# Gate projections (beta and decay) computed from the raw residual rows in fp32 and packed by token quarter into one PSUM bank

A Trainium2 kernel in Tile, reviewed for correctness before it was run.

## The reference

~~~python
import math
import jax, jax.numpy as jnp
from jax import lax
import numpy as np
D_MODEL = 1024
BATCH = 1
SEQ = 1024
DEPTH = 2
N_META = 16
CHUNK = 64
N_PAD = (-N_META) % CHUNK
DN_HEADS = 4
DN_HEAD_DIM = 128
DN_WIDTH = DN_HEADS * DN_HEAD_DIM
SC_GROUPS = 4
SC_WIDTH = D_MODEL - DN_WIDTH
MIX_WIDTH = DN_WIDTH + SC_WIDTH
DN_CONV = 3
SC_CONV = 3
D_FF = ((-(-8 * D_MODEL // 3) + 255) // 256) * 256
RMS_EPS = 1e-6
L2_EPS = 1e-6
IN_SIZES = (3 * DN_WIDTH, DN_WIDTH, 2 * DN_HEADS, 2 * DN_HEADS, SC_WIDTH, SC_WIDTH, SC_WIDTH)
IN_WIDTH = 4 * DN_WIDTH + 4 * DN_HEADS + 3 * SC_WIDTH
kernel_name = "hymba_gdn_shortconv_encoder"
def rmsnorm(x, w):
    xf = x.astype(jnp.float32)
    y = xf * lax.rsqrt(jnp.mean(xf * xf, axis=-1, keepdims=True) + RMS_EPS)
    return (y * w.astype(jnp.float32)).astype(x.dtype)
def l2norm(x):
    xf = x.astype(jnp.float32)
    return xf * lax.rsqrt(jnp.sum(xf * xf, axis=-1, keepdims=True) + L2_EPS)
def depthwise_conv_centred(x, w):
    K, C = w.shape
    return lax.conv_general_dilated(
        x, w.astype(x.dtype)[:, None, :], window_strides=(1,),
        padding=[(K // 2, K // 2)], dimension_numbers=('NWC', 'WIO', 'NWC'),
        feature_group_count=C)
def chunk_gated_delta_rule(q, k, v, g, beta):
    Bsz, T, H, Dk = q.shape
    Dv = v.shape[-1]
    N = T // CHUNK
    def to_chunks(t):
        return jnp.swapaxes(t.reshape((Bsz, N, CHUNK) + t.shape[2:]), 2, 3)
    q = to_chunks(q) * (Dk ** -0.5)
    k = to_chunks(k)
    v = to_chunks(v)
    g = to_chunks(g)
    beta = to_chunks(beta)
    G = jnp.cumsum(g, axis=-1)
    incl = jnp.tril(jnp.ones((CHUNK, CHUNK), dtype=bool))
    strict = jnp.tril(jnp.ones((CHUNK, CHUNK), dtype=bool), -1)
    decay_mat = jnp.exp(jnp.where(incl, G[..., :, None] - G[..., None, :], -jnp.inf))
    kb = k * beta[..., None]
    vb = v * beta[..., None]
    M = jnp.where(strict, jnp.einsum('bnhid,bnhjd->bnhij', kb, k) * decay_mat, 0.0)
    A = M + jnp.eye(CHUNK, dtype=M.dtype)
    u = lax.linalg.triangular_solve(A, vb, left_side=True, lower=True, unit_diagonal=True)
    w = lax.linalg.triangular_solve(A, kb * jnp.exp(G)[..., None], left_side=True, lower=True,
                                    unit_diagonal=True)
    attn = jnp.einsum('bnhid,bnhjd->bnhij', q, k) * decay_mat
    q_dec = q * jnp.exp(G)[..., None]
    k_dec = k * jnp.exp(G[..., -1:] - G)[..., None]
    g_last = jnp.exp(G[..., -1])
    def step(S, inp):
        u_c, w_c, qd_c, kd_c, a_c, gl_c = inp
        v_new = u_c - jnp.einsum('bhcd,bhde->bhce', w_c, S)
        o = jnp.einsum('bhcd,bhde->bhce', qd_c, S) + jnp.einsum('bhij,bhje->bhie', a_c, v_new)
        S = S * gl_c[..., None, None] + jnp.einsum('bhcd,bhce->bhde', kd_c, v_new)
        return S, o
    S0 = jnp.zeros((Bsz, H, Dk, Dv), jnp.float32)
    xs = tuple(jnp.moveaxis(t, 1, 0) for t in (u, w, q_dec, k_dec, attn, g_last))
    _, o = lax.scan(step, S0, xs)
    o = jnp.transpose(o, (1, 0, 3, 2, 4))
    return o.reshape(Bsz, T, H, Dv)
def hybrid_mixer(h, w_in, conv_qkv_w, a_log, dt_bias, dn_norm_w, sc_conv_w, w_out):
    Bsz, L, _ = h.shape
    proj = h @ w_in.astype(h.dtype)
    idx = list(np.cumsum(IN_SIZES)[:-1])
    qkv, z, b_raw, a_raw, sc_b, sc_c, sc_h = jnp.split(proj, idx, axis=-1)
    qkv = jax.nn.silu(depthwise_conv_centred(qkv, conv_qkv_w))
    q, k, v = jnp.split(qkv, 3, axis=-1)
    q = l2norm(q.reshape(Bsz, L, DN_HEADS, DN_HEAD_DIM))
    k = l2norm(k.reshape(Bsz, L, DN_HEADS, DN_HEAD_DIM))
    v = v.reshape(Bsz, L, DN_HEADS, DN_HEAD_DIM).astype(jnp.float32)
    beta = jax.nn.sigmoid(b_raw.astype(jnp.float32)).reshape(Bsz, L, 2, DN_HEADS)
    g = -jnp.exp(a_log.astype(jnp.float32)) * jax.nn.softplus(
        a_raw.astype(jnp.float32).reshape(Bsz, L, 2, DN_HEADS) + dt_bias.astype(jnp.float32))
    def lpad(t):
        return jnp.pad(t, ((0, 0), (N_PAD, 0)) + ((0, 0),) * (t.ndim - 2))
    def flip(t):
        return jnp.flip(t, axis=1)
    qp, kp, vp, gp, bp = lpad(q), lpad(k), lpad(v), lpad(g), lpad(beta)
    o_fwd = chunk_gated_delta_rule(qp, kp, vp, gp[:, :, 0], bp[:, :, 0])
    o_bwd = flip(chunk_gated_delta_rule(flip(qp), flip(kp), flip(vp),
                                        flip(gp[:, :, 1]), flip(bp[:, :, 1])))
    o = (o_fwd + o_bwd)[:, N_PAD:]
    o = o * lax.rsqrt(jnp.mean(o * o, axis=-1, keepdims=True) + RMS_EPS)
    zf = z.astype(jnp.float32).reshape(Bsz, L, DN_HEADS, DN_HEAD_DIM)
    o = (o * dn_norm_w.astype(jnp.float32) * jax.nn.silu(zf)).reshape(Bsz, L, DN_WIDTH)
    o = o.astype(h.dtype)
    y_sc = sc_b * depthwise_conv_centred(sc_c * sc_h, sc_conv_w)
    mix = jnp.concatenate([o, y_sc], axis=-1)
    return mix @ w_out.astype(h.dtype)
def swiglu(h, w_gate_up, w_down):
    gate, up = jnp.split(h @ w_gate_up.astype(h.dtype), 2, axis=-1)
    return (jax.nn.silu(gate) * up) @ w_down.astype(h.dtype)
def setup_inputs(seed: int = 0) -> dict:
    key = jax.random.key(seed)
    ks = jax.random.split(key, 16)
    f32 = jnp.float32
    x = jax.random.normal(ks[0], (BATCH, SEQ, D_MODEL), f32)
    meta_tokens = jax.random.normal(ks[1], (N_META, D_MODEL), f32)
    norm1_w = 1.0 + 0.01 * jax.random.normal(ks[2], (DEPTH, D_MODEL), f32)
    w_in = jax.random.normal(ks[3], (DEPTH, D_MODEL, IN_WIDTH), f32) * D_MODEL ** -0.5
    conv_qkv_w = jax.random.normal(ks[4], (DEPTH, DN_CONV, 3 * DN_WIDTH), f32) * DN_CONV ** -0.5
    a_log = jnp.log(jax.random.uniform(ks[5], (DEPTH, 2, DN_HEADS), f32, minval=1.0, maxval=16.0))
    dt = jnp.exp(jax.random.uniform(ks[6], (DEPTH, 2, DN_HEADS), f32,
                                    minval=math.log(1e-3), maxval=math.log(1e-1)))
    dt_bias = dt + jnp.log(-jnp.expm1(-dt))
    dn_norm_w = 1.0 + 0.01 * jax.random.normal(ks[7], (DEPTH, DN_HEAD_DIM), f32)
    sc_conv_w = jax.random.normal(ks[8], (DEPTH, SC_CONV, SC_WIDTH), f32) * SC_CONV ** -0.5
    w_out = jax.random.normal(ks[9], (DEPTH, MIX_WIDTH, D_MODEL), f32) * MIX_WIDTH ** -0.5
    norm2_w = 1.0 + 0.01 * jax.random.normal(ks[10], (DEPTH, D_MODEL), f32)
    w_gate_up = jax.random.normal(ks[11], (DEPTH, D_MODEL, 2 * D_FF), f32) * D_MODEL ** -0.5
    w_down = jax.random.normal(ks[12], (DEPTH, D_FF, D_MODEL), f32) * D_FF ** -0.5
    final_norm_w = 1.0 + 0.01 * jax.random.normal(ks[13], (D_MODEL,), f32)
    return {"x": x, "meta_tokens": meta_tokens, "norm1_w": norm1_w, "w_in": w_in,
            "conv_qkv_w": conv_qkv_w, "a_log": a_log, "dt_bias": dt_bias,
            "dn_norm_w": dn_norm_w, "sc_conv_w": sc_conv_w, "w_out": w_out,
            "norm2_w": norm2_w, "w_gate_up": w_gate_up, "w_down": w_down,
            "final_norm_w": final_norm_w}
def reference(x, meta_tokens, norm1_w, w_in, conv_qkv_w, a_log, dt_bias, dn_norm_w,
              sc_conv_w, w_out, norm2_w, w_gate_up, w_down, final_norm_w):
    Bsz = x.shape[0]
    meta = jnp.broadcast_to(meta_tokens.astype(x.dtype)[None], (Bsz, N_META, D_MODEL))
    h = jnp.concatenate([meta, x], axis=1)
    for l in range(DEPTH):
        h = h + hybrid_mixer(rmsnorm(h, norm1_w[l]), w_in[l], conv_qkv_w[l], a_log[l],
                             dt_bias[l], dn_norm_w[l], sc_conv_w[l], w_out[l])
        h = h + swiglu(rmsnorm(h, norm2_w[l]), w_gate_up[l], w_down[l])
    h = rmsnorm(h, final_norm_w)
    return h[:, N_META:]
_drawn_inputs = setup_inputs
def setup_inputs(seed=0):
    import zlib
    import numpy as np
    out = dict(_drawn_inputs(seed))
    spreads = {}
    factors = {'meta_tokens': 2.865,
     'norm1_w': 3.116,
     'dn_norm_w': 8.0,
     'norm2_w': 6.153,
     'final_norm_w': 5.486}
    for name, (base, spread) in spreads.items():
        noise = np.random.default_rng([zlib.crc32(name.encode()), seed]).standard_normal(out[name].shape)
        drawn = base * np.exp(spread * noise) if base else spread * noise
        out[name] = __import__('jax').numpy.asarray(drawn.astype(out[name].dtype))
    for name, factor in factors.items():
        out[name] = (out[name] * factor).astype(out[name].dtype)
    return out
~~~

## The kernel before

This version passed the check below.

Parts that the change does not touch are left out, as marked.

~~~python
from contextlib import ExitStack
import concourse.bass as bass
import concourse.tile as tile
from concourse import mybir
from concourse._compat import with_exitstack
F32 = mybir.dt.float32
F32R = mybir.dt.float32r
BF16 = mybir.dt.bfloat16
AF = mybir.ActivationFunctionType
ALU = mybir.AluOpType
DEPTH = 2
D = 1024
KT = 8
NMETA = 16
L = 1040
H = 4
HD = 128
FT = 22
EPS = 1e-6
WK = 4
BIG = 1e30
C_ID, C_UT, C_LT, C_NF, C_NB, C_SEL, C_SEL2, C_MISC = 0, 128, 256, 384, 512, 640, 656, 672
C_W = 673
P_L = 65
P_N1, P_N2, P_CV, P_SC, P_DN = 0, 8, 16, 52, 64
P_W = 2 * P_L + 8
FULL = [(0, 348), (348, 694), (694, 1040)]
TAIL = [(16, 528), (528, 1040)]
LATE = [(14, 356), (356, 698), (698, 1040)]
NP = FT // 2
BLOCKS = (3, 3, 3, 2)
@with_exitstack
def trunk(ctx: ExitStack, tc: tile.TileContext, xT, w_in, w_ba, w_out, w_gu, w_dn,
          par_d, alog_d, dtb_d, cst_d, eye_d, out):
    nc = tc.nc
    sb = ctx.enter_context(tc.tile_pool(name="sb", bufs=1))
    wp = ctx.enter_context(tc.tile_pool(name="wp", bufs=3))
    dram = ctx.enter_context(tc.tile_pool(name="dram", bufs=1, space=bass.MemoryType.DRAM))
    psp = ctx.enter_context(tc.tile_pool(name="psp", bufs=2, space=bass.MemoryType.PSUM))
# ... lines 40 to 43 left out
    def big(tag, dt=F32):
        return sb.tile([128, 4, L], dt, tag=tag, name=nm(tag))
    def row(tag, dt=F32, bufs=1):
        return sb.tile([128, L], dt, tag=tag, bufs=bufs, name=nm(tag))
    def t2k(tag):
        return sb.tile([128, 4, 128], F32, tag="ck2", bufs=5, name=nm(tag))
    def c4k(tag="c"):
        return sb.tile([128, L], F32, tag="c", bufs=2, name=nm(tag))
    def bank(tag):
        return psp.tile([128, 512], F32, tag=tag, bufs={"acc": 3, "a": 1, "f": 2, "b": 2}[tag], name=nm("p" + tag))
    def pa():
        return bank("a")
    turn = [0]
    def pacc():
        return bank("acc")
    def pwide():
# ... lines 60 to 65 left out
    def after(ins, prev):
        if prev is not None:
            tc.add_manual_dep(ins.ins, prev.ins.name, dep, reason="order")
# ... lines 69 to 80 left out
    par = sb.tile([128, P_W], F32, name="par")
    dma(par, par_d)
    ones = sb.tile([128, 128], F32, name="ones")
    nc.vector.memset(ones, 1.0)
    epsc = sb.tile([128, 1], F32, name="epsc")
# ... lines 86 to 92 left out
    def wsplit(src, hi, lo, raw=None):
        kk = src.shape[1]
        if raw is None:
            raw = wp.tile([128, WK, 128], F32, tag="raw", bufs=2, name=nm("raw"))
# ... lines 97 to 99 left out
    def wload(src, nk):
        res = []
        step = min(nk, WK)
        for k0 in range(0, nk, step):
            kk = min(step, nk - k0)
            hi = wp.tile([128, WK, 128], F32R, tag="whi", name=nm("whi"))
            lo = wp.tile([128, WK, 128], F32R, tag="wlo", name=nm("wlo"))
# ... lines 107 to 110 left out
    def dense_by_halves(ws, xs, chunks, evac, tags):
        banks = [bank(t) for t in tags]
        K = len(xs)
# ... lines 114 to 126 left out
    def dense(ws, xs, chunks, evac, pool=None):
        for (n0, n1) in chunks:
            n = n1 - n0
            ps = (pool or pacc)()
            K = len(xs)
# ... lines 132 to 153 left out
    def split_scaled(h, wcol, xh, xl):
        act(out=xh, in_=h, func=AF.Copy, scale=wcol)
        return stt(out=xl, in0=h, scalar=wcol, in1=xh.bitcast(F32), op0=ALU.mult, op1=ALU.subtract)
    def add_sq(h, ss, first, add=nc.vector.tensor_tensor, dve=False, prev=None):
        if first:
            after(act(out=ss, in_=h, func=AF.Square), prev)
# ... lines 160 to 168 left out
    def final_scale(parts):
        nt = sum(t.shape[1] for t in parts[0]) // 128
        ps = bank("a")
        for j in range(nt):
            for i, ts_ in enumerate(parts):
                t = ts_[j // 2][:, 128 * (j % 2):128 * (j % 2) + 128]
                mm(ps[:, j:j + 1], t, ones[:, 0:1], start=(i == 0), stop=(i == len(parts) - 1))
        r = sb.tile([128, 4], F32, tag="st", bufs=2, name=nm("rt"))[:, 0:nt]
        act(out=r, in_=ps[:, 0:nt], func=AF.Sqrt, scale=1.0 / D, bias=cols["eps"])
        nc.vector.reciprocal(out=r, in_=r)
        dg = t2k("dg")[:, 0:nt, :]
        spread[0] = tt(out=dg, in0=ident.unsqueeze(1).to_broadcast([128, nt, 128]), in1=r.unsqueeze(2).to_broadcast([128, nt, 128]), op=ALU.mult)
        bc = bank("b")
        for j in range(nt):
            mm(bc[:, 128 * j:128 * j + 128], ones, dg[:, j, :], start=True, stop=True)
        return bc[:, 0:128 * nt]
    def finish_bc(ss, n0, n1, dst, ps=None):
        e = (n1 - n0) // 4
        sums = ps is None
        ps = bank("a") if sums else ps
        for j in range(4 if sums else 0):
            mm(ps[32 * j:32 * j + 32, 0:e], ones[:, 0:32], ss[:, n0 + e * j:n0 + e * j + e], start=True, stop=True, skip_group_check=True)
        r = c4k("r")[:, 0:e]
        act(out=r, in_=ps[:, 0:e], func=AF.Sqrt, scale=1.0 / D, bias=cols["eps"])
        nc.vector.reciprocal(out=r, in_=r)
        dma(dst[:, 0:e], r.rearrange("(a b) c -> a b c", b=32)[:, 0, :])
        if 4 * e == L:
# ... lines 196 to 198 left out
    S = [(("a0", "a1", "a2"), "a3"), (("b0", "b1", "b2"), "b3")]
    def new_x(tags):
        (t0, t1, t2), r = tags
        A, B, C = big(t0, F32R), big(t1, F32R), big(t2, F32R)
        R = [row(r, F32R, 3) for _ in range(3)] + [row(r + "f", F32R)]
        return [(A[:, k, :], B[:, k, :]) for k in range(4)] + [(C[:, k, :], R[k]) for k in range(4)]
    x = new_x(S[0])
    h0 = [big(S[1][0][0]), big(S[1][0][1])]
    ss = row("rstd")
    hv = [h0[m // 4][:, m % 4, :] for m in range(KT)]
    lasts = []
    pre = {}
    for m in range(KT):
        cs = FULL if m == 0 else [(0, L)]
        for (n0, n1) in cs:
            dma(hv[m][:, n0:n1], xT[m][:, n0:n1])
            if n0 == 0 and m == 0:
                pre[4] = wload(w_in[0, 4], KT)
        for (n0, n1) in cs:
            lasts.append(split_scaled(hv[m][:, n0:n1], par[:, P_N1 + m:P_N1 + m + 1], x[m][0][:, n0:n1], x[m][1][:, n0:n1]))
        if m == 3:
            pre[5] = wload(w_in[0, 5], KT)
    fps = []
    def first_sums(m0):
        if m0 == 0:
            fps.append(bank("b"))
        for m in range(m0, m0 + 4):
            sq = c4k("sq")
            act(out=sq, in_=hv[m], func=AF.Square)
            for j in range(4):
                mm(fps[0][32 * j:32 * j + 32, 0:260], ones[:, 0:32], sq[:, 260 * j:260 * j + 260], start=(m == 0), stop=(m == KT - 1), skip_group_check=True)
        if m0 == 4:
            finish_bc(ss, 0, L, dram.tile([4, 260], F32, name=nm("rsd")), fps[0])
    jobs.extend([None, lambda: first_sums(0), lambda: first_sums(4)])
    ident = sb.tile([128, 128], F32, name="ident")
    utri = sb.tile([128, 128], F32, name="utri")
    ltri = sb.tile([128, 128], F32, name="ltri")
    sel = sb.tile([128, 36], F32, name="sel")
    misc = sb.tile([128, 1], F32, name="misc")
    dma(ident, cst_d[:, C_ID:C_ID + 128])
    dma(utri, cst_d[:, C_UT:C_UT + 128])
    dma(ltri, cst_d[:, C_LT:C_LT + 128])
    nc.vector.memset(sel, 0.0)
    nc.vector.memset(sel[:, 3:4], 1.0)
    dma(misc, cst_d[:, C_MISC:C_MISC + 1])
    mask16 = misc[:, 0:1]
    cols["eps"] = epsc
    alog = sb.tile([128, 2, 8], F32, name="alog")
    dtb = sb.tile([128, 2, 8], F32, name="dtb")
    dma(alog, alog_d.partition_broadcast(128))
    dma(dtb, dtb_d.partition_broadcast(128))
    hsrc = xT
    for l in range(DEPTH):
        last = l == DEPTH - 1
        X, Y = S[l % 2], S[1 - l % 2]
        pcol = lambda c: par[:, l * P_L + c:l * P_L + c + 1]
        rstd = ss
        base = tc.cur_priority
        o0 = 16 if last else 0
        ochunks = TAIL if last else FULL
        q0 = 14 if last else 0
        qchunks = LATE if last else FULL
        def inproj(i, evac, pool=None, chunks=FULL):
            ws = pre.pop(i) if i in pre else wload(w_in[l, i], KT)
            dense(ws, x, chunks, evac, pool)
        def to_row(t):
            def f(ps, n0, n1):
                tt(out=t[:, n0:n1], in0=ps, in1=rstd[:, n0:n1], op=ALU.mult)
            return f
        def to_row_late(t):
            def f(ps, n0, n1):
                nc.vector.tensor_copy(t[:, n0:n1], ps)
            return f
        def trow():
            return row(Y[1], F32, 3)
        def conv(src, dst, wc, prev=None, a=0):
            b = a + 2 if a else 0
            after(act(out=dst[:, b:L], in_=src[:, b:L], func=AF.Copy, scale=pcol(wc + 1)), prev)
            stt(out=dst[:, max(b, 1):L], in0=src[:, max(b, 1) - 1:L - 1], scalar=pcol(wc), in1=dst[:, max(b, 1):L], op0=ALU.mult, op1=ALU.add)
            stt(out=dst[:, b:L - 1], in0=src[:, b + 1:L], scalar=pcol(wc + 2), in1=dst[:, b:L - 1], op0=ALU.mult, op1=ALU.add)
        szd = dram.tile([4, 128, L], F32, name=nm("szd"))
        yd = dram.tile([4, 128, L], F32, name=nm("yd"))
        vkd = dram.tile([9, 128, 2, 512], F32, name=nm("vkd"))
        qkd = dram.tile([9, 128, 512], F32, name=nm("qkd"))
        gd = dram.tile([72, 128], F32, name=nm("gd"))
        rnd = dram.tile([8, L], F32, name=nm("rnd"))
        od = dram.tile([9, 128, 512], F32, name=nm("od"))
        hd = dram.tile([KT, 128, L], F32, name=nm("hd"))
        m0d = dram.tile([2, 2, 4, 16, 16], F32, name=nm("m0d"))
        rsd = [dram.tile([4, 260], F32, name=nm("rsd")) for _ in range(2)]
        off = sb.tile([128, 2, 128], F32, tag="off", name=nm("off"))
        dma(off.rearrange("p a b -> p (a b)"), cst_d[:, C_NF:C_NF + 256])
        gt = big("P0")
        wr = gt[:, 3, 0:128].rearrange("p (k m) -> p k m", k=8)
        wb = big("P1", F32R)[:, 0, 0:256].rearrange("p (k m) -> p k m", k=8)
        def gate_weights():
            dma(wr, w_ba[l])
            act(out=wb[:, :, 0:16], in_=wr, func=AF.Copy)
            tt(out=wb[:, :, 16:32], in0=wr, in1=wb[:, :, 0:16].bitcast(F32), op=ALU.subtract)
        def gates():
            bat = gt[:, 0, :]
            for (n0, n1) in FULL:
                ps = pacc()
                for k in range(KT):
                    for j in range(2):
                        mm(ps[0:32, :n1 - n0], wb[:, k, :], x[k][j][:, n0:n1], start=(k == 0 and j == 0), stop=(k == 7 and j == 1))
                tt(out=bat[0:32, n0:n1], in0=ps[0:32, :n1 - n0], in1=rstd[0:32, n0:n1], op=ALU.mult)
            scr = gt[:, 1, :]
            turned = scr[:, 608:896].rearrange("p (c e) -> p c e", e=32)
            tok = bat[0:32, 16:L].rearrange("p (c x) -> p c x", x=128)
            nc.vector.memset(turned[:, 0, :], 0.0)
            nc.vector.transpose(out=turned[0:32, 0, :], in_=bat[0:32, 0:32])
            for a in range(4):
                nc.vector.transpose(out=turned[32 * a:32 * a + 32, 1:9, :], in_=tok[:, :, 32 * a:32 * a + 32])
            psv = scr[:, 896:1040].rearrange("p (c e) -> p c e", e=16)
            tt(out=psv, in0=turned[:, :, 0:16], in1=turned[:, :, 16:32], op=ALU.add)
            def small(n):
                return sb.tile([128, 2, 9, 4], F32, tag=n, name=nm(n))
            def fl(t):
                return t.rearrange("p a b c -> p (a b c)")
            g, negG, nGb, negE, gl, bkd = (small(n) for n in ("g", "negG", "nGb", "negE", "gl", "bkd"))
            sv = [scr[:, 144 * i:144 * i + 144] for i in range(4)]
            psv = scr[:, 896:1040].rearrange("p (c q e) -> p c q e", c=9, q=2)
            for d in range(2):
                tt(out=sv[0][:, 36 * d:36 * d + 36].rearrange("p (c h) -> p c h", c=9), in0=psv[:, :, 1, 4 * d:4 * d + 4],
                   in1=dtb[:, l, 4 * d:4 * d + 4].unsqueeze(1).to_broadcast([128, 9, 4]), op=ALU.add)
                ts(out=sv[0][:, 72 + 36 * d:108 + 36 * d].rearrange("p (c h) -> p c h", c=9), in0=psv[:, :, 0, 4 * d:4 * d + 4], scalar1=-1.0, scalar2=None, op0=ALU.mult)
            act(out=sv[1], in_=sv[0], func=AF.Abs)
            act(out=sv[1], in_=sv[1], func=AF.Exp, scale=-1.0)
            ts(out=sv[2], in0=sv[1], scalar1=2.0, scalar2=None, op0=ALU.add)
            nc.vector.reciprocal(out=sv[2], in_=sv[2])
            tt(out=sv[1], in0=sv[1], in1=sv[2], op=ALU.mult)
            tt(out=sv[2], in0=sv[1], in1=sv[1], op=ALU.mult)
            ts(out=sv[3], in0=sv[2], scalar1=1.0 / 17.0, scalar2=None, op0=ALU.mult)
            for q in (15, 13, 11, 9, 7, 5, 3):
                stt(out=sv[3], in0=sv[3], scalar=1.0 / q, in1=sv[2], op0=ALU.add, op1=ALU.mult)
            stt(out=sv[3], in0=sv[3], scalar=1.0, in1=sv[1], op0=ALU.add, op1=ALU.mult)
            ts(out=sv[0], in0=sv[0], scalar1=0.0, scalar2=None, op0=ALU.max)
            stt(out=sv[0], in0=sv[3], scalar=2.0, in1=sv[0], op0=ALU.mult, op1=ALU.add)
            nA = scr[:, 600:608]
            act(out=nA, in_=alog[:, l, :], func=AF.Exp)
            ts(out=nA, in0=nA, scalar1=-1.0, scalar2=None, op0=ALU.mult)
            for d in range(2):
                tt(out=g[:, d], in0=sv[0][:, 36 * d:36 * d + 36].rearrange("p (c h) -> p c h", c=9),
                   in1=nA[:, 4 * d:4 * d + 4].unsqueeze(1).to_broadcast([128, 9, 4]), op=ALU.mult)
                ts(out=g[:, d, 0, :], in0=g[:, d, 0, :], scalar1=mask16, scalar2=None, op0=ALU.mult)
            psG = bank("b")
            for d in range(2):
                mm(psG[:, 36 * d:36 * d + 36], (utri, ltri)[d], fl(g)[:, 36 * d:36 * d + 36], start=True, stop=True)
            mm(psG[:, 72:144], ones, fl(g), start=True, stop=True)
            ts(out=fl(negG), in0=psG[:, 0:72], scalar1=-1.0, scalar2=None, op0=ALU.mult)
            psT = bank("b")
            nc.tensor.transpose(psT[0:72, 0:128], fl(negG), ident)
            grows = gt[0:72, 2, 0:128]
            nc.vector.tensor_copy(grows, psT[0:72, 0:128])
            dma(gd, grows)
            tt(out=fl(nGb), in0=fl(negG), in1=sv[0][:, 72:144], op=ALU.subtract)
            act(out=fl(negE), in_=psG[:, 0:72], func=AF.Exp)
            ts(out=fl(negE), in0=fl(negE), scalar1=-1.0, scalar2=None, op0=ALU.mult)
# ... lines 358 to 360 left out
            return g, negG, nGb, negE, gl, bkd
        kq = {"q": big(Y[0][1]), "k": big(Y[0][0])}
        QT, KTt = kq["q"], kq["k"]
        if last:
            nc.gpsimd.memset(QT[:, :, 0:16], 0.0)
        def normalise(dst, l2, r):
            r4 = row(Y[1] + "f")[:, 0:260]
            act(out=r4, in_=l2[:, 0:260], func=AF.Sqrt, scale=1.0, bias=epsc)
            nc.vector.reciprocal(out=r4, in_=r4)
            for h in range(H):
                qdma(rnd[r + h].rearrange("(a c) -> a c", a=4), r4.rearrange("(a b) c -> a b c", b=32)[:, h, :])
            for h in range(H):
                bc = c4k("bc")
                qdma(bc, rnd[r + h].partition_broadcast(128))
                tt(out=dst[:, h, :], in0=dst[:, h, :], in1=bc, op=ALU.mult)
        B = [slice(32 * b, 32 * b + 32) for b in range(4)]
        def to_tokens(src, half, col, q, prev=None):
            s0 = 16 + 512 * half
            kt = t2k("kt").rearrange("p a b -> p (a b)")
            after(nc.vector.transpose(out=kt, in_=src[:, s0:s0 + 512]), prev)
            for a in range(4):
                q(vkd[1 + 4 * half:5 + 4 * half, :, col[0], col[1] + 32 * a:col[1] + 32 * a + 32].rearrange("c (b i) j -> i (c b) j", i=32),
                  kt[B[a]].rearrange("i (t j) -> i t j", j=32))
        def k_turn(h, half):
            if half is None:
                kt = t2k("kt")[:, :, 0:32]
                after(nc.vector.transpose(out=kt, in_=KTt[:, :, 0:32]), None)
                for a in range(4):
                    dma(vkd[0, 0:16, 1, :].rearrange("i (h a j) -> a i h j", h=4, a=4)[a], kt[32 * a:32 * a + 16])
            else:
                to_tokens(KTt[:, h, :], half, (1, 128 * h), dma)
        at0 = [sb.tile([16, 4, 16], F32, tag=f"at0{d}", name=nm("at0")) for d in range(2)]
        P0 = [sb.tile([16, 4, 16], F32, tag=f"P0{d}", name=nm("P0")) for d in range(2)]
        dirs0 = [0] if last else [0, 1]
        dtd = dram.tile([9, 2, 128, 512], F32, name=nm("dtd"))
# ... lines 396 to 400 left out
        def chunk_p(c):
            if not Pd:
                Pd.extend(sb.tile([128, 4 * L], F32, tag=f"P{d}", name=nm("P")) for d in range(2))
                Pv.extend(p[:, 0:4096].rearrange("p (q i) -> p q i", i=128) for p in Pd)
                p_ = sb.tile([128, 4 * L], F32, tag=Y[0][2], name=nm("ptm"))
# ... lines 406 to 451 left out
        def sub_start():
            nonlocal Tm
            tmp0.append(big(Y[0][2]))
            Tm = sb.tile([128, 2, 128], F32, tag="off", name=nm("Tm")).rearrange("p a b -> p (a b)")
# ... lines 456 to 474 left out
        def invert(d):
            P_ = Pv[d]
            W, Xi = subs[d]
            tmp = tmp0[0] if d == 0 else big(Y[0][2])
            XB = tmp[:, 3, 0:1024].rearrange("p (q c) -> p q c", q=32)
            ZB = W.rearrange("p a b -> p (a b)").rearrange("p (q i) -> p q i", q=32)
# ... lines 481 to 485 left out
            QS = tmp[:, 2, 0:1024].rearrange("p (q c) -> p q c", q=32)
# ... lines 487 to 490 left out
            def first():
                for qs in halves:
                    ps = fb(32)
                    low(lambda: [mm(ps[B[s], q - qs.start, :], P_[B[f], q, B[s]], XB[B[f], q, :], start=True, stop=True, skip_group_check=True)
                                 for q in range(qs.start, qs.stop) for (f, s) in pairs])
                    for (f, s) in pairs:
                        act(out=QS[B[s], qs, :], in_=ps[B[s]], func=AF.Copy, scale=-1.0)
            def second():
                for qs in halves:
                    ps = fb(32)
                    low(lambda: [mm(ps[B[f], q - qs.start, :], QS[B[s], q, :], P_[B[s], q, B[s]], start=True, stop=True, skip_group_check=True)
                                 for q in range(qs.start, qs.stop) for (f, s) in pairs])
                    for (f, s) in pairs:
                        act(out=P_[B[f], qs, B[s]], in_=ps[B[f]], func=AF.Copy)
            def third():
                f, s = pairs[0]
                fo, so = 32 * (f % 2), 32 * (s % 2)
                for qs in halves:
                    ps = fb(32)
                    low(lambda: [mm(ps[B[s], q - qs.start, :], P_[B[s], q, B[s]], QS[B[s], q, :], start=True, stop=True) for q in range(qs.start, qs.stop)])
                    act(out=X64[B[s], qs, fo:fo + 32], in_=ps[B[s]], func=AF.Copy)
                    nc.vector.tensor_copy(X64[B[f], qs, fo:fo + 32], XB[B[f], qs, :])
                    nc.vector.tensor_copy(X64[B[s], qs, so:so + 32], XB[B[s], qs, :])
                    nc.vector.memset(X64[B[f], qs, so:so + 32], 0.0)
            F_, S_ = (slice(0, 64), slice(64, 128)) if d == 0 else (slice(64, 128), slice(0, 64))
            def merges(a, b):
# ... lines 517 to 524 left out
                if a is not None:
                    act(out=X64[S_, 8 * a:8 * a + 8, :], in_=pa_[S_], func=AF.Copy, scale=-1.0)
                if b is not None:
                    act(out=P_[F_, 8 * b:8 * b + 8, S_], in_=pb_[F_], func=AF.Copy)
            steps = [(0, None), (1, 0), (2, 1), (3, 2), (None, 3)]
            return [first, second, third] + [lambda a=a, b=b: merges(a, b) for a, b in steps]
        l2s = {}
        def sums(which, q, sq_):
            if which not in l2s:
                l2s[which] = bank("f")
            for j, (n0, n1) in enumerate([(260 * j, 260 * j + 260) for j in range(4)]):
                mm(l2s[which][32 * j:32 * j + 32, :n1 - n0], sel[:, 3 - q:35 - q], sq_[:, n0:n1], start=(q == 0), stop=(q == 3), skip_group_check=True)
            if q == 3 and which == "k":
                normalise(KTt, l2s["k"], 4)
            elif q == 3:
                query_lengths(l2s["q"])
        def query_lengths(l2):
            r4 = t2k("r4").rearrange("p a b -> p (a b)")[:, 0:260]
            nc.vector.tensor_copy(r4, l2[:, 0:260])
            for h in range(H):
                qdma(rnd[h].rearrange("(a c) -> a c", a=4), r4.rearrange("(a b) c -> a b c", b=32)[:, h, :])
            rows = t2k("rows").rearrange("p a b -> p (a b)")[0:36, 0:128]
            nc.gpsimd.memset(rows, 0.0)
            for h in range(H):
                qdma(rows[9 * h:9 * h + 1, 0:16], rnd[h:h + 1, 0:16])
                qdma(rows[9 * h + 1:9 * h + 9, :], rnd[h, 16:L].rearrange("(c p) -> c p", p=128))
            def turn():
                ps = pa()
                low(lambda: nc.tensor.transpose(ps[:, 0:36], rows, ident[0:36, 0:36]))
                ts(out=g[:, 0].rearrange("p c h -> p h c"), in0=ps[:, 0:36].rearrange("p (h c) -> p h c", h=4), scalar1=HD * EPS, scalar2=HD * EPS * EPS, op0=ALU.mult, op1=ALU.add)
            jobs.append(turn)
        def lengths(which, q, row_, buf):
            b = 16 if last and which == "q" else 0
            act(out=row_[:, b:L], in_=row_[:, b:L], func=AF.Silu)
            act(out=buf, in_=row_, func=AF.Square)
            jobs.append(lambda: sums(which, q, buf))
        seq = (4, 5, 6, 7, 0, 1, 2, 3)
        for pos, i in enumerate(seq):
            hh = pos % 4
            if pos == 2:
                gate_weights()
                evp[0] = base - 60000
            t = trow()
            late = pos < (2, 1)[l]
            if l > 0 and pos == 0:
                dense_by_halves(wload(w_in[l, i], KT), x, FULL, to_row_late(t), first_banks)
            else:
                inproj(i, to_row_late(t) if late else to_row(t), pfirst if l == 0 and pos == 1 else None, qchunks if i < 4 else FULL)
            def convolved(hi=None, lo=None, i=i, hh=hh, t=t, late=late):
                if late:
                    after(tt(out=t, in0=t, in1=rstd, op=ALU.mult), lo)
                dst = (QT if i < 4 else KTt)[:, hh, :]
                conv(t, dst, P_CV + 3 * i, hi, q0 if i < 4 else 0)
                if i >= 4:
                    lengths("k", hh, dst, t)
            if l == 0 and pos == 0:
                held = convolved
                continue
            if l == 0 and pos == 1:
                pre[seq[2]] = wload(w_in[l, seq[2]], KT)
                held(*lastw)
            convolved()
            if pos == 2:
                g, negG, nGb, negE, gl, bkd = gates()
            nxt = seq[pos + 1] if pos < 7 else 8
            if nxt not in pre:
                pre[nxt] = wload(w_in[l, nxt], KT)
            if pos == 3:
                jobs2.extend([None, None, None] + [lambda c=c: chunk_p(c) for c in range(9)])
        for hh in range(4):
            lengths("q", hh, QT[:, hh, :], c4k("sq"))
        qs_ = jobs[-4:]
        del jobs[-4:]
        jobs.extend([None, None, None, lambda: [f() for f in qs_]])
        assert not jobs2
        sub_start()
        substitute(0)
        mmp[0] = base + 1000000
        def z_tile(m):
# ... lines 604 to 606 left out
            act(out=t, in_=t, func=AF.Silu)
            nc.gpsimd.tensor_scalar(out=t, in0=t, scalar1=pcol(P_DN), scalar2=1.0, op0=ALU.mult, op1=ALU.mult)
            dma(szd[m][:, o0:L], t)
        def low(f):
# ... lines 611 to 615 left out
        def v_store(i, v, c0):
            if c0 == 0:
                vm = t2k("vm")[:, 0, 0:32]
                nc.vector.transpose(out=vm, in_=v[:, 0:32])
                for a in range(4):
                    adma(vkd[0, 0:16, 0, 128 * i + 32 * a:128 * i + 32 * a + 32], vm[32 * a:32 * a + 16])
# ... lines 622 to 624 left out
        for i in range(4):
            t = trow()
            if i == 3:
                turns = [(0, None)] + [(h, half) for half in range(2) for h in range(H)]
                jobs4.extend([lambda a=a: k_turn(*a) for a in turns])
            if i == 2:
                jobs2.extend([None if last and c == 0 else lambda c=c: chunk_a(c) for c in ca])
            if i == 3:
                jobs3.extend([None] * (2 * l) + invert(0))
# ... lines 634 to 636 left out
            act(out=v, in_=v, func=AF.Silu)
            jobs.extend([lambda i=i, v=v, c0=c0: v_store(i, v, c0) for c0 in (0, 1, 5)])
        def sc_tile(i):
            t0 = trow()
            inproj(16 + 3 * i, to_row(t0), chunks=qchunks)
            ptt(out=t0[:, q0:L], in0=t0[:, q0:L], in1=rstd[:, q0:L], op=ALU.mult)
            def times(t):
                def f(ps, n0, n1):
# ... lines 645 to 672 left out
        rec = sb.tile([128, 4 * L], F32, tag=Y[0][2], name=nm("rec"))
        O = QT
# ... lines 675 to 775 left out
        def finalize(c, n, s0, ob, pof):
# ... lines 777 to 781 left out
            st = sb.tile([128, 4], F32, tag="st", bufs=2, name=nm("st"))
# ... lines 783 to 832 left out
        oh, ol = (sb.tile([128, 4, L], F32R, tag=f"P{d}", name=nm("o")) for d in range(2))
        E = (L - o0) // 4
        NB = 2 * E
# ... lines 836 to 878 left out
        def t_split_w(T, k, z):
            hi, lo = (t[:, k % 4, :].rearrange("p (g e) -> p g e", g=2) for t in T)
            split_scaled(hx(k, z), pcol(P_N2 + k), hi, lo)
        def t_sum(k, z, src, col, other, op=ALU.subtract):
            stt(out=hx(k, z), in0=src, scalar=col, in1=other, op0=ALU.mult, op1=op)
        ad = dram.tile([FT, 128, L], F32, name=nm("ad"))
        ring = [None]
        wn = [0]
        def wslot(early=False):
            i = 0 if early else wn[0] % 7
            wn[0] += not early
            if i in (0, 2, 4):
                return tuple(wp.tile([128, WK, 128], F32R, tag=t, name=nm(t)) for t in ("whi", "wlo"))
# ... lines 892 to 903 left out
        TURN = ("acc", "f", "acc", "b", "acc", "f", "b", "a")
# ... lines 905 to 907 left out
        CW = E if E * 4 > 1024 else NB
        NJ = NB // CW
# ... lines 910 to 917 left out
        def raw4(tag):
            if tag == "raw":
                return wp.tile([128, WK, 128], F32, tag="raw", bufs=2, name=nm("raw"))
# ... lines 921 to 929 left out
        NE = 4
# ... lines 931 to 945 left out
        npar = sb.tile([128, 4], F32, tag="npar", name=nm("npar"))
        ts(out=npar, in0=par[:, l * P_L + P_N2:l * P_L + P_N2 + 4], scalar1=-1.0, scalar2=None, op0=ALU.mult)
        X0, X1 = hb
        T = {}
# ... lines 950 to 991 left out
        SEVEN = ("P2", "P5", "P3", "P1", "P6", "P7", "P4")
        BH = {"P2": (1, 0), "P3": (1, 1), "P1": (0, 0), "P7": (0, 0)}
        NBK = len(BLOCKS)
        NU = 4 * NBK
        UNITS = [(p, b, m) for p in SEVEN for b in range(NBK) for m in range(4)]
        td = dram.tile([NP, 128, NB], F32, name=nm("td"))
        dw = {}
        nr = [0, 0, 0]
        S_UP = 8
# ... lines 1001 to 1028 left out
        def s_sum(which, n, room=None):
            S = s_raw(n)
# ... lines 1031 to 1045 left out
        def w_unit(u):
# ... lines 1047 to 1049 left out
            if i in (0, 4, 6):
                hi, lo = (wp.tile([128, WK, 128], F32R, tag=t, name=nm(t)).rearrange("p a b -> p (a b)")[:, 0:384] for t in ("whi", "wlo"))
# ... lines 1052 to 1099 left out
        LEAD = 5
# ... lines 1101 to 1126 left out
        for f in range(FT):
# ... lines 1128 to 1133 left out
            W = {}
# ... lines 1135 to 1217 left out
        def next_rows(q):
            if q == 0:
                x.clear()
                A = big(Y[0][0], F32R)
                x.extend((A[:, 2 * k, :], A[:, 2 * k + 1, :]) for k in range(2))
            elif q == 2:
                R = [row(Y[1], F32R, 3) for _ in range(3)] + [row(Y[1] + "f", F32R)]
                x.extend((R[2 * k], R[2 * k + 1]) for k in range(2))
            else:
                B, C = big(Y[0][1], F32R), big(Y[0][2], F32R)
# ... lines 1228 to 1250 left out
        else:
            for q in range(4):
# ... lines 1253 to 1257 left out
                put(U7 + q // 2, weigh, hx(4 + q, 1), 4 + q)
        def scaled(bc, pieces, rows=range(KT), prev=None):
            for m in rows[::2]:
                for q in (m, m + 1):
# ... lines 1262 to 1267 left out
        if last:
            put(U7 + 3, lambda: scaled(final_scale([[ss[:, n0:n1] for (n0, n1) in outer]]), outer))
        TO = {"P2": (0, 0, ALU.add), "P1": (0, 0, ALU.add), "P5": (1, 1, ALU.add), "P3": (0, 1, ALU.add),
              "P6": (0, 1, ALU.add), "P7": (1, 1, ALU.add), "P4": (1, 0, ALU.add)}
        FIRST = {"P2": (0, 0), "P5": (1, 1), "P3": (0, 1), "P7": (1, 0)}
        bks = {}
        unit_end = None
        def products(u, ps, c0, c1, st, en):
            wh, wl = dw["w", u]
            for k in range(BLOCKS[UNITS[u][1]]):
                th, tl = t_slot(NP * (u // NU) + 3 * (u % NU // 4) + k)
                e = en and k == BLOCKS[UNITS[u][1]] - 1
                mm(ps, wh[:, k, :], th[:, c0:c1], start=st and k == 0, stop=False, skip_group_check=True)
                mm(ps, wh[:, k, :], tl[:, c0:c1], start=False, stop=False, skip_group_check=True)
                r = mm(ps, wl[:, k, :], th[:, c0:c1], start=False, stop=e, skip_group_check=True)
            return r
        for u, (p, b, m) in enumerate(UNITS):
            if b == 1 and p in FIRST:
                dh, z = FIRST[p]
                q = 4 * dh + m
                after(dma(hx(q, z), half(hd[q][:, o0:L], z)), unit_end)
            for fn in under[u]:
                fn()
            if p in ("P2", "P5", "P1") and b == 0:
                if u == 3 * NU:
                    first_banks = [TURN[(bn[0] + 1 + i) % 8] for i in range(3)]
                for j in range(NJ):
                    bks[m, j] = bank({"P5": ("b", "a", "b", "acc"), "P1": ("acc", "f", "acc", "f")}[p][m]) if last and p != "P2" else pbank()
            if last and p == "P4" and b >= 2:
                continue
            for j in range(NJ):
                ps = bks[m, j]
                unit_end = products(u, ps[:, :CW], CW * j, CW * j + CW, p in ("P2", "P5", "P1") and b == 0, b == NBK - 1)
                if b == NBK - 1:
                    dh, z, op = TO[p]
                    h = part(hr[4 * dh + m], z, j)
                    tt(out=h, in0=pin(ps), in1=h, op=op)
            if p == "P4" and b == NBK - 1:
                split_next(4 + m, 0)
                squares(4 + m, 0)
        if not last:
            finish_bc(ss, 0, L, rsd[1])
            for q in range(4, KT):
                dma(hd[q], hr[q])
        else:
            bc = None
            middle = [(cut[1], cut[2])]
            for c in range(2):
                n0, n1 = cut[1] + 256 * c, cut[1] + 256 * c + 256
                for m in range(4):
                    q, v = 4 + m, hr[4 + m][:, n0:n1]
                    for b in range(2, NBK):
                        products(6 * NU + 4 * b + m, bks[m, 0][:, 256 * c:256 * c + 256], 256 * c, 256 * c + 256, False, b == NBK - 1)
                    prev = tt(out=v, in0=bks[m, 0][:, 256 * c:256 * c + 256], in1=v, op=ALU.add)
                    if m < 3:
                        add_sq(v, ss[:, n0:n1], False)
                    else:
                        sq = c4k("sq")[:, 0:256]
                        act(out=sq, in_=v, func=AF.Square)
                    weigh(v, q)
                    if c == 1 and m == 2:
                        scaled(bc, middle, range(2), prev)
                if c == 1:
                    scaled(bc, middle, range(2, 6), prev)
                    b0 = bc
                bc = final_scale([[ss[:, n0:n1]], [sq]])
            scaled(b0, middle, range(6, 8), spread[0])
            scaled(bc, [(n0, n1)])
        hsrc = hd
_NAMES = ["xT", "w_in", "w_ba", "w_out", "w_gu", "w_dn", "par", "alog", "dtb", "cst", "eye"]
def layout(**inp):
    import numpy as np
    f = lambda n: np.asarray(inp[n], dtype=None)
    a = {}
    h = np.concatenate([f("meta_tokens"), f("x")[0]], axis=0)
    a["xT"] = np.ascontiguousarray(h.T).reshape(8, 128, L)
    def tiles(w, kt):
        d, k, m = w.shape
        return np.ascontiguousarray(w.reshape(d, kt, 128, m // 128, 128).transpose(0, 3, 2, 1, 4))
    wi = f("w_in")
    order = [wi[:, :, 0:2048]]
    for i in range(4):
        for base in (2576, 3088, 2064):
            order.append(wi[:, :, base + 128 * i:base + 128 * i + 128])
    a["w_in"] = tiles(np.concatenate(order, axis=2), 8)
    a["w_ba"] = np.ascontiguousarray(wi[:, :, 2048:2064].reshape(DEPTH, 8, 128, 16).transpose(0, 2, 1, 3))
    a["w_out"] = tiles(f("w_out"), 8)
    gu = tiles(f("w_gate_up"), 8)
    a["w_gu"] = np.ascontiguousarray(gu.reshape(DEPTH, 2, FT, 128, 8, 128).transpose(0, 2, 1, 3, 4, 5))
    a["w_dn"] = tiles(f("w_down"), FT)
    par = np.zeros((128, P_W), np.float32)
    for l in range(DEPTH):
        o = l * P_L
        par[:, o + P_N1:o + P_N1 + 8] = f("norm1_w")[l].reshape(8, 128).T
        par[:, o + P_N2:o + P_N2 + 8] = f("norm2_w")[l].reshape(8, 128).T
        par[:, o + P_CV:o + P_CV + 36] = f("conv_qkv_w")[l].reshape(3, 12, 128).transpose(2, 1, 0).reshape(128, 36)
        par[:, o + P_SC:o + P_SC + 12] = f("sc_conv_w")[l].reshape(3, 4, 128).transpose(2, 1, 0).reshape(128, 12)
        par[:, o + P_DN] = f("dn_norm_w")[l]
    par[:, 2 * P_L:2 * P_L + 8] = f("final_norm_w").reshape(8, 128).T
    a["par"] = par
    a["alog"] = np.ascontiguousarray(f("a_log").reshape(DEPTH, 8))
    a["dtb"] = np.ascontiguousarray(f("dt_bias").reshape(DEPTH, 8))
# ... lines 1370 to 1383 left out
def kernel(**inputs):
# ... lines 1385 to 1390 left out
    for name in _NAMES:
        arrays[f"in_{name}"] = lay[name]
        args.append(nc.dram_tensor(f"in_{name}", lay[name].shape, mybir.dt.from_np(lay[name].dtype), kind="ExternalInput").ap())
    args.append(nc.dram_tensor("out_0", (8, 128, 1024), F32, kind="ExternalOutput").ap())
# ... lines 1395 to 1400 left out
~~~

## The change

The change takes the 16 gate columns out of the split hi/lo path. It folds `norm1_w` into a zero-padded fp32 weight `wb` and multiplies it straight with the unnormalised rows `hv[m]`, applying `rstd` afterwards. The four 32-token quarters of each 128-token chunk go to the four 32-partition quadrants of one bank, so a single full-height 32×32 block transpose brings the tokens of all these chunks onto partitions. In layer 0 the products ride along with the sums of squares, and in layer 1 they follow the first in-projection and read the residual still held in `hr`.

~~~diff
--- before.py
+++ after.py
@@ -226,8 +226,9 @@
             sq = c4k("sq")
             act(out=sq, in_=hv[m], func=AF.Square)
             for j in range(4):
                 mm(fps[0][32 * j:32 * j + 32, 0:260], ones[:, 0:32], sq[:, 260 * j:260 * j + 260], start=(m == 0), stop=(m == KT - 1), skip_group_check=True)
+            gate_products(m)
         if m0 == 4:
             finish_bc(ss, 0, L, dram.tile([4, 260], F32, name=nm("rsd")), fps[0])
     jobs.extend([None, lambda: first_sums(0), lambda: first_sums(4)])
     ident = sb.tile([128, 128], F32, name="ident")
@@ -250,9 +251,9 @@
     hsrc = xT
     for l in range(DEPTH):
         last = l == DEPTH - 1
         X, Y = S[l % 2], S[1 - l % 2]
-        pcol = lambda c: par[:, l * P_L + c:l * P_L + c + 1]
+        pcol = lambda c, n=1: par[:, l * P_L + c:l * P_L + c + n]
         rstd = ss
         base = tc.cur_priority
         o0 = 16 if last else 0
         ochunks = TAIL if last else FULL
@@ -289,37 +290,40 @@
         off = sb.tile([128, 2, 128], F32, tag="off", name=nm("off"))
         dma(off.rearrange("p a b -> p (a b)"), cst_d[:, C_NF:C_NF + 256])
         gt = big("P0")
         wr = gt[:, 3, 0:128].rearrange("p (k m) -> p k m", k=8)
-        wb = big("P1", F32R)[:, 0, 0:256].rearrange("p (k m) -> p k m", k=8)
+        wb = gt[:, 3, 128:384].rearrange("p (k m) -> p k m", k=8)
+        gps = []
         def gate_weights():
-            dma(wr, w_ba[l])
-            act(out=wb[:, :, 0:16], in_=wr, func=AF.Copy)
-            tt(out=wb[:, :, 16:32], in0=wr, in1=wb[:, :, 0:16].bitcast(F32), op=ALU.subtract)
+            qdma(wr, w_ba[l])
+            nc.vector.memset(wb, 0.0)
+            tt(out=wb[:, :, 0:16], in0=wr, in1=pcol(P_N1, 8).unsqueeze(2).to_broadcast([128, 8, 16]), op=ALU.mult)
+        def by_chunk(t, j):
+            return t[:, 16:L].rearrange("p (c b i) -> p c b i", c=8, b=4)[:, :, j, :]
+        def gate_products(m):
+            if not gps:
+                gps.append(bank("a"))
+            st, en = m == 0, m == KT - 1
+            for j in range(4):
+                mm(gps[0][32 * j:32 * j + 32, 0:256].rearrange("p (c i) -> p c i", c=8), wb[:, m, :], by_chunk(hv[m], j), start=st, stop=en, skip_group_check=True)
+            mm(gps[0][0:32, 256:288], wb[:, m, :], hv[m][:, 0:32], start=st, stop=en, skip_group_check=True)
         def gates():
-            bat = gt[:, 0, :]
-            for (n0, n1) in FULL:
-                ps = pacc()
-                for k in range(KT):
-                    for j in range(2):
-                        mm(ps[0:32, :n1 - n0], wb[:, k, :], x[k][j][:, n0:n1], start=(k == 0 and j == 0), stop=(k == 7 and j == 1))
-                tt(out=bat[0:32, n0:n1], in0=ps[0:32, :n1 - n0], in1=rstd[0:32, n0:n1], op=ALU.mult)
-            scr = gt[:, 1, :]
+            bat, scr = gt[:, 0, :], gt[:, 1, :]
+            for j in range(4):
+                p = slice(32 * j, 32 * j + 32)
+                tt(out=bat[p, 0:256].rearrange("p (c i) -> p c i", c=8), in0=gps[0][p, 0:256].rearrange("p (c i) -> p c i", c=8), in1=by_chunk(rstd, j)[p], op=ALU.mult)
+            tt(out=bat[0:32, 256:288], in0=gps[0][0:32, 256:288], in1=rstd[0:32, 0:32], op=ALU.mult)
             turned = scr[:, 608:896].rearrange("p (c e) -> p c e", e=32)
-            tok = bat[0:32, 16:L].rearrange("p (c x) -> p c x", x=128)
             nc.vector.memset(turned[:, 0, :], 0.0)
-            nc.vector.transpose(out=turned[0:32, 0, :], in_=bat[0:32, 0:32])
-            for a in range(4):
-                nc.vector.transpose(out=turned[32 * a:32 * a + 32, 1:9, :], in_=tok[:, :, 32 * a:32 * a + 32])
-            psv = scr[:, 896:1040].rearrange("p (c e) -> p c e", e=16)
-            tt(out=psv, in0=turned[:, :, 0:16], in1=turned[:, :, 16:32], op=ALU.add)
+            nc.vector.transpose(out=turned[0:32, 0, :], in_=bat[0:32, 256:288])
+            nc.vector.transpose(out=scr[:, 640:896], in_=bat[:, 0:256])
             def small(n):
                 return sb.tile([128, 2, 9, 4], F32, tag=n, name=nm(n))
             def fl(t):
                 return t.rearrange("p a b c -> p (a b c)")
             g, negG, nGb, negE, gl, bkd = (small(n) for n in ("g", "negG", "nGb", "negE", "gl", "bkd"))
             sv = [scr[:, 144 * i:144 * i + 144] for i in range(4)]
-            psv = scr[:, 896:1040].rearrange("p (c q e) -> p c q e", c=9, q=2)
+            psv = turned[:, :, 0:16].rearrange("p c (q e) -> p c q e", q=2)
             for d in range(2):
                 tt(out=sv[0][:, 36 * d:36 * d + 36].rearrange("p (c h) -> p c h", c=9), in0=psv[:, :, 1, 4 * d:4 * d + 4],
                    in1=dtb[:, l, 4 * d:4 * d + 4].unsqueeze(1).to_broadcast([128, 9, 4]), op=ALU.add)
                 ts(out=sv[0][:, 72 + 36 * d:108 + 36 * d].rearrange("p (c h) -> p c h", c=9), in0=psv[:, :, 0, 4 * d:4 * d + 4], scalar1=-1.0, scalar2=None, op0=ALU.mult)
@@ -560,15 +564,18 @@
             jobs.append(lambda: sums(which, q, buf))
         seq = (4, 5, 6, 7, 0, 1, 2, 3)
         for pos, i in enumerate(seq):
             hh = pos % 4
+            if pos == 0:
+                gate_weights()
             if pos == 2:
-                gate_weights()
                 evp[0] = base - 60000
             t = trow()
             late = pos < (2, 1)[l]
             if l > 0 and pos == 0:
                 dense_by_halves(wload(w_in[l, i], KT), x, FULL, to_row_late(t), first_banks)
+                for m in range(KT):
+                    gate_products(m)
             else:
                 inproj(i, to_row_late(t) if late else to_row(t), pfirst if l == 0 and pos == 1 else None, qchunks if i < 4 else FULL)
             def convolved(hi=None, lo=None, i=i, hh=hh, t=t, late=late):
                 if late:
@@ -1332,9 +1339,9 @@
                     b0 = bc
                 bc = final_scale([[ss[:, n0:n1]], [sq]])
             scaled(b0, middle, range(6, 8), spread[0])
             scaled(bc, [(n0, n1)])
-        hsrc = hd
+        hsrc, hv = hd, hr
 _NAMES = ["xT", "w_in", "w_ba", "w_out", "w_gu", "w_dn", "par", "alog", "dtb", "cst", "eye"]
 def layout(**inp):
     import numpy as np
     f = lambda n: np.asarray(inp[n], dtype=None)
~~~

## The check

The check is the build for the chip, then a run in the instruction-level simulator with its race detector on. The run must end, and the outputs must be finite and agree with the reference within bounds. The ways it can end:

A. it passes
B. a data race: two accesses to the same memory (SBUF, PSUM or DRAM) that nothing orders, a PSUM bank conflict among them
C. a semaphore race: a wait that different increments can meet, or an increment or clear that is not ordered with a wait and can change what the wait sees
D. deadlock or hang: instructions wait on each other for ever, whether the build finds the cycle, the simulator stops, or the run times out
E. NaN or inf turns up in an output or on the way
F. wrong values: finite, but they differ from the reference by more than the check allows
G. a read of memory that was never written or still holds another tile's data, or an access out of bounds
H. the build refuses the kernel: no space, an operand or instruction that the hardware rules do not allow, or a check of the builder such as low-precision accumulation
I. the chip stops the program with an error

## The review, before the run

**Weights.** `wb[:, :, 0:16]` is `wr` times `pcol(P_N1, 8)` broadcast over the 16 columns. The `par` layout gives column k the norm weights of row tile k, so this is right. The memset covers columns 16:32, so nothing is read unwritten. `gate_weights()` now runs at `pos == 0`, before the jobs that call `gate_products`. That name is bound by the time `first_sums` runs.

**Layout.** `by_chunk` gives [128, 8, 32]: 8 chunks of quarter j. After the transpose, `scr[32j+i, 640+32c+e]` holds gate e of token 16+128c+32j+i. That is `turned[:, 1:9, :]`, as before. Tokens 0..31 go to columns 256:288 and then to `turned[0:32, 0, :]`. `bat` is fully written where it is read, and `sv` and `nA` end at 608, below `turned`.

**Lifetimes, layer 0.** `hv` lives in tags b0 and b1, which KTt and QT reuse. The products are traced in the pos 0 jobs, and the first KTt write comes with `held(...)` at pos 1. This is safe.

**Lifetimes, layer 1.** `hr` is full width, as `dma(hd[q], hr[q])` shows. Its tile is in lines not shown, probably tags a0/a1. If so, `nc.gpsimd.memset(QT[:, :, 0:16], 0.0)` is written in the code before the last read of `hr`. It would wait for that tile's release. No visible input of `gate_products` depends on the memset, so this delays it without a cycle.

**Bank "a".** It has one slot, held from the first product until `gates()`. The visible users in between are `finish_bc` with a given `ps`, which takes no bank, and possibly `pfirst`. The reads in `gates()` need only `gps` and `rstd`, so a later "a" tile can wait without a cycle.

**Accumulation in `gps[0]`: least trusted.** Five accumulation groups are open together across m = 0..7 in one bank. Quadrants 1, 2 and 3 hold one group each. Quadrant 0 holds two:
- `gps[0][32 * j:32 * j + 32, 0:256]` at j = 0
- `mm(gps[0][0:32, 256:288], ..., start=st, ...)`

Both use `st = m == 0`. The Trainium skill's page "PSUM — Partial Sum Buffer" says a start matmul clears the written-bits over the whole 2 KiB bank on each quadrant it touches, not just over its own columns.

Trace of quadrant 0:
- m=0, j=0, start: clears the quadrant, writes 0:256, sets those bits.
- m=0, columns 256:288, start: clears the quadrant's bits again, 0:256 included, and sets only 256:288.
- m=1, j=0, no start: bits of 0:256 are clear, so the product overwrites the m=0 partial sum.
- m=2..7: accumulate normally.

The j=0 result is therefore the sum over m=1..7. Columns 256:288 are complete, and so are quadrants 1 to 3. `skip_group_check=True` silences the check on overlapping groups. The older sums in `first_sums` are safe because each quadrant has a single group.

**Size.** Every token with (t−16) mod 128 < 32 is hit, 256 of the 1024 real tokens, in both layers. Each loses 128 of 1024 contraction terms in all 16 gate values. With `norm1_w` scaled by 3.116 the raw gates have a spread near 3.1, so the missing part has a spread near 3.1·√(1/8) ≈ 1.1. That goes into the sigmoid and the softplus, then through the recurrence to other tokens. Everything stays finite: sigmoid and exp of negative decays are bounded, and softplus of a finite value is finite. An error this large is far beyond rounding in a kernel that splits its operands to keep fp32 accuracy.

**Races and rules.** All writes to `gps` are on TensorE in order. The DVE reads follow through tile dependencies, and operand quadrants match (`by_chunk(rstd, j)[p]` with `gps[0][p, ...]`). Output starts at 32j with 32 columns are legal and already used.

Chances: A 5%, B 1%, C 1%, D 4%, E 1%, F 84%, G 1%, H 3%, I 0%.
Forecast: F

## The result

The version gave wrong values.

~~~text
output 0 (1, 1024, 1024): relative error 9.260e-02 (under 2e-2 is asked for); farthest at (0, 18, 923): -9.757965087890625 for -2.8731651306152344
~~~

## The repair

A later version passed the same check. Against the failing version:

~~~diff
--- before.py
+++ after.py
@@ -297,21 +297,22 @@
             qdma(wr, w_ba[l])
             nc.vector.memset(wb, 0.0)
             tt(out=wb[:, :, 0:16], in0=wr, in1=pcol(P_N1, 8).unsqueeze(2).to_broadcast([128, 8, 16]), op=ALU.mult)
         def by_chunk(t, j):
             return t[:, 16:L].rearrange("p (c b i) -> p c b i", c=8, b=4)[:, :, j, :]
         def gate_products(m):
             if not gps:
                 gps.append(bank("a"))
             st, en = m == 0, m == KT - 1
-            for j in range(4):
-                mm(gps[0][32 * j:32 * j + 32, 0:256].rearrange("p (c i) -> p c i", c=8), wb[:, m, :], by_chunk(hv[m], j), start=st, stop=en, skip_group_check=True)
-            mm(gps[0][0:32, 256:288], wb[:, m, :], hv[m][:, 0:32], start=st, stop=en, skip_group_check=True)
+            for j in (3, 2, 1, 0):
+                ended = mm(gps[0][32 * j:32 * j + 32, 0:256].rearrange("p (c i) -> p c i", c=8), wb[:, m, :], by_chunk(hv[m], j), start=st, stop=en, skip_group_check=True)
+            for k in range(KT if en else 0):
+                ended = after(mm(gps[0][0:32, 256:288], wb[:, k, :], hv[k][:, 0:32], start=k == 0, stop=k == KT - 1, skip_group_check=True), ended)
         def gates():
             bat, scr = gt[:, 0, :], gt[:, 1, :]
             for j in range(4):
                 p = slice(32 * j, 32 * j + 32)
                 tt(out=bat[p, 0:256].rearrange("p (c i) -> p c i", c=8), in0=gps[0][p, 0:256].rearrange("p (c i) -> p c i", c=8), in1=by_chunk(rstd, j)[p], op=ALU.mult)
             tt(out=bat[0:32, 256:288], in0=gps[0][0:32, 256:288], in1=rstd[0:32, 0:32], op=ALU.mult)
             turned = scr[:, 608:896].rearrange("p (c e) -> p c e", e=32)
             nc.vector.memset(turned[:, 0, :], 0.0)
             nc.vector.transpose(out=turned[0:32, 0, :], in_=bat[0:32, 256:288])
@@ -457,19 +458,22 @@
             nonlocal Tm
             tmp0.append(big(Y[0][2]))
             Tm = sb.tile([128, 2, 128], F32, tag="off", name=nm("Tm")).rearrange("p a b -> p (a b)")
             v = [tmp0[0][:, i, 0:1024] for i in range(4)]
             for d in range(2):
                 W, Xi = (v[0], v[2]) if d == 0 else [c4k("x")[:, 0:1024] for _ in range(2)]
                 W, Xi, dg = (t.rearrange("p (a b) -> p a b", a=32) for t in (W, Xi, v[3 - 2 * d]))
                 dma(Xi, eye_d)
                 for b in range(4):
-                    act(out=dg[B[b]], in_=Pv[d][B[b], :, B[b]], func=AF.Copy)
+                    if d == 0:
+                        act(out=dg[B[b]], in_=Pv[d][B[b], :, B[b]], func=AF.Copy)
+                    else:
+                        nc.gpsimd.tensor_copy(dg[B[b]], Pv[d][B[b], :, B[b]])
                 nc.vector.transpose(out=W, in_=dg.rearrange("p q i -> p i q"))
                 subs[d] = W, Xi
         def substitute(d):
             W, Xi = subs[d]
             prev = subs.get("end")
             for j in (range(0, 31) if d == 0 else range(31, 0, -1)):
                 i0, i1, a0, a1 = (j + 1, 32, 0, j + 1) if d == 0 else (0, j, j, 32)
                 sh = [128, i1 - i0, a1 - a0]
                 t = Tm[:, 0:sh[1] * sh[2]].rearrange("p (a b) -> p a b", a=sh[1])
~~~

## Which parts matter

Each of these was run through the same check:

- only the part of the repair at lines 306 to 308 (from `for j in range(4):`) of the failing version: passed the check
- only the part of the repair at lines 466 to 466 (from `act(out=dg[B[b]], in_=Pv[d][B[b], :, B[b]], func=AF.Copy)`) of the failing version: gave wrong values, as before

## Why

The fault is in `gate_products`, which opens two accumulation groups in the same PSUM bank and the same 32-partition quadrant and advances them in turn. With `st, en = m == 0, m == KT - 1`, each call issues four matmuls into `gps[0][32 * j:32 * j + 32, 0:256]`. It then issues `mm(gps[0][0:32, 256:288], wb[:, m, :], hv[m][:, 0:32], start=st, stop=en, skip_group_check=True)`. The j = 0 group and this last group both lie on partitions 0 to 31 of the bank.

The Trainium skill's page "PSUM — Partial Sum Buffer" says that a start matmul clears the written-bits over the whole 2 KiB bank, on every quadrant its output touches. The data stay. A matmul without start overwrites wherever the bit is clear.

In code order, quadrant 0 goes through these steps:

1. m = 0, j = 0, start: columns 0:256 receive the first product and their bits are set.
2. m = 0, columns 256:288, start: the quadrant's bits are cleared, those of 0:256 included. Only 256:288 are set again.
3. m = 1, j = 0, no start: the bits of 0:256 are clear, so the product replaces the m = 0 sum.
4. m = 2 to 7: both groups add as intended.

The j = 0 columns end as the sum over m = 1 to 7, with 128 of the 1024 contraction terms missing. Quadrants 1 to 3 hold one group each and are complete. Columns 256:288 are complete too.

Through `by_chunk`, j = 0 holds the tokens for which (t − 16) mod 128 is below 32. All 16 gate values of those tokens go wrong in both layers, since layer 1 calls the same function. The values then enter beta and the decay, and the recurrence carries the error to other tokens.

Everything stays finite, so the first complaint is the comparison: `relative error 9.260e-02 (under 2e-2 is asked for)`. The farthest element, `(0, 18, 923)`, is token 34 once the 16 meta tokens are counted, and (34 − 16) mod 128 = 18 falls in the damaged quarter.

The cure is in the part at lines 306 to 308, which passed alone. It takes the 256:288 group out of the interleaving. At m = 7 it runs all eight of that group's products after the four quarters are finished: `for k in range(KT if en else 0):` with `start=k == 0`. Its start still clears the bits of 0:256, but nothing accumulates there any more, and the data remain.

The order `(3, 2, 1, 0)` makes the j = 0 matmul the last quarter issued. `after(..., ended)` then ties the tail's first product to it. This is a real cure: `skip_group_check=True` is still on every call, so no check was silenced or satisfied.

The part at line 466, which moves the d = 1 diagonal copies from ScalarE to GpSimd, has nothing to do with the fault. Run alone it gave wrong values as before.

The runs do not separate the deferred group from the reversed order and the `after` edge, so whether the last two are needed is not settled. If the scheduler had put the tail's m = 0 product first, the tail would have lost its first term instead. The message does not strictly exclude that, because errors in meta tokens also spread. The part at lines 306 to 308, with its order as written, removes both cases.

## On a chip

The fault would do the same harm on a chip: the first partial sum of quadrant 0 is overwritten, and the gates come out wrong with no error raised. This rests on the Trainium skill's page "PSUM — Partial Sum Buffer", which reports the bank-by-quadrant clearing and the loss of the other group's sum as measured on trn2; no chip run is shown.

## The review in hindsight

The review was right, in both the letter and the cause. The deciding step was to list the groups open in `gps[0]` by quadrant instead of by column, which showed two in quadrant 0, and then to walk the written-bits through m = 0 and m = 1. It also set this apart from the neighbouring code in `first_sums`, which uses the same start and stop pattern safely because each quadrant holds one group.

Its set of damaged tokens, (t − 16) mod 128 < 32, contains the token of the reported worst element.

One small gap: the trace takes the two m = 0 starts in code order, and the review says that the writes to `gps` are on TensorE in order but not what keeps them so. With the order turned round, the other group would lose its first term, so the set of tokens hit first would differ; no run shows whether the error would then still exceed the bound.

## What to carry to other kernels

When several accumulation groups are packed into one PSUM bank, list for each 32-partition quadrant which groups are open at the same time; disjoint columns do not protect them when each has its own start. If two in one quadrant each begin with a start matmul while the other is unfinished, the earlier one loses its partial sum. Check that one group is finished, in the order issued, before the next starts in that quadrant, or that each has its own quadrant or bank, or, for groups on disjoint columns, that only the first matmul issued in that quadrant has start. Where the group check is switched off, this trace has to be done by hand, because the fault raises no error of its own and shows as wrong numbers.
